# A change to a kernel

A Trainium2 kernel in raw Bass. Each change is traced through the code before it is run; then its result is given, and at the end why.

## The inputs

From the reference program:

~~~python
D_MODEL = 1024
BATCH = 1
SEQ = 512
DEPTH = 2
N_CONV_LAYERS = DEPTH // 2
N_ATTN_LAYERS = DEPTH - N_CONV_LAYERS
CONV_WIDTH = 3
HEAD_DIM = 64
N_HEADS = D_MODEL // HEAD_DIM
BRANCHES = ((128, 1), (512, 4), (2048, 16))
N_BRANCHES = len(BRANCHES)
Q_WIDTH = N_BRANCHES * N_HEADS * HEAD_DIM
D_FF = -(-8 * D_MODEL // (3 * 256)) * 256
ROPE_THETA = 10000.0
RMS_EPS = 1e-6
NEG_INF = -1e30
DEPTH_2 = 1
D_MIX = D_MODEL
N_Q_HEADS = 8
N_KV_HEADS = 2
Q_PER_KV = N_Q_HEADS // N_KV_HEADS
D_ATTN = N_Q_HEADS * HEAD_DIM
D_CONV = D_MIX - D_ATTN
CONV_WIDTH_2 = 31
WINDOW = 128
BLOCK = 128
N_BUCKETS = 32
MAX_EXACT = N_BUCKETS // 2
MAX_DISTANCE = 128
D_FF_2 = int(math.ceil(8 * D_MODEL / 3 / 256) * 256)
EPS = 1e-6
D_Q = N_Q_HEADS * HEAD_DIM
D_KV = N_KV_HEADS * HEAD_DIM
D_IN = D_Q + 2 * D_KV + 2 * D_CONV
_drawn_inputs = setup_inputs
def setup_inputs(seed=0):
    out = dict(first_inputs(seed))
    for name, value in second_inputs(seed + 1).items():
        if name != "x":
            out[name + "_2"] = value
    return out
def setup_inputs(seed=0):
    import zlib
    import numpy as np
    out = dict(_drawn_inputs(seed))
    spreads = {}
    factors = {'ffn_post_g_2': 3.055, 'conv_dw_b_2': 3.68, 'conv_ln_b_2': 7.568, 'attn_sinks_2': 8.0}
    for name, (base, spread) in spreads.items():
        noise = np.random.default_rng([zlib.crc32(name.encode()), seed]).standard_normal(out[name].shape)
        drawn = base * np.exp(spread * noise) if base else spread * noise
        out[name] = __import__('jax').numpy.asarray(drawn.astype(out[name].dtype))
    for name, factor in factors.items():
        out[name] = (out[name] * factor).astype(out[name].dtype)
    return out
~~~

## The kernel

This version passes the check below. Parts that the changes do not touch are left out, as marked.

~~~python
import itertools
import math
from contextlib import ExitStack
import numpy as np
import concourse.bass as bass
from concourse import mybir
F32 = mybir.dt.float32
F32R = mybir.dt.float32r
BF16 = mybir.dt.bfloat16
I32 = mybir.dt.int32
ACT = mybir.ActivationFunctionType
ALU = mybir.AluOpType
AX = mybir.AxisListType
P = 128
S = 512
# ... lines 16 to 21 left out
EPS = 1e-6
NEG = -1e30
TAPS1 = 3
# ... lines 25 to 32 stand in the diff
GROUP = 9
WARM = 13
FIRST_WARM = 11
MOVE = 8 * 16
PIECES = [(0, 1), (1, 2), (2, 4), (4, 6), (6, 8)]
# ... lines 38 to 47 left out
DIAG2 = IN2 + 7
OUT2A = DIAG2 + 2
PW2 = OUT2A + 2
# ... lines 51 to 66 left out
CDW = 0
CDB = CDW + TAPS2 * CB
# ... lines 69 to 74 left out
KEPT = [(), (1, 2, 3), (1, 2, 3), (), (1, 2, 3), ()]
# ... lines 76 to 87 left out
HALVES = [slice(0, S // 2), slice(S // 2, S)]
PLAIN = 4
Q = S
QB11, QT1, QT3, QT2, QB22, QB21, QT4 = range(7)
RAW_OF = {QB11: 0, QT4: 1, QB22: 2, QB21: 3}
FS2, FS3, FS4, FS1 = range(4)
FORM_UNITS = FC - PLAIN
# ... lines 95 to 115 left out
class SelfOrder:
    def __init__(self, eng, sem):
        self.eng, self.sem, self.n, self.i, self.per = eng, sem, 0, None, 0
    def mark(self, ins):
        ins.then_inc(self.sem, 1)
        self.n += 1
# ... lines 122 to 143 left out
def interleaved(units, chunks):
    done = 0
    for n, (pair, names) in enumerate(GROUP_STEPS):
# ... lines 147 to 167 left out
def program(nc, x_t, pos, w_all, par, par2, masks, ident_c, zr_c, rel, onehot, skew, h_save, out_t):
    ctx = ExitStack()
    with ctx:
        cursor = [-(-nc.sbuf_base // 32) * 32]
        def sb(name, shape, dt=F32, at=None):
            size = int(np.prod(shape[1:])) * (2 if dt == BF16 else 4)
            if at is None:
                at = cursor[0]
                cursor[0] += -(-size // 32) * 32
            assert at + size <= nc.sbuf_usable_end, (name, at + size)
            return nc.alloc_sbuf_tensor_at(name, shape, dt, offset=at)
        def sem(name):
            return ctx.enter_context(nc.semaphore(name))
        h_at = cursor[0]
        h = sb("h", [P, KC, S])
        w_raw = [sb(f"w_raw{p}", [P, UNIT]) for p in range(2)]
# ... lines 184 to 188 left out
        part = sb("part", [P, KC, S], at=x_hi_at)
# ... lines 190 to 192 left out
        region = cursor[0]
# ... lines 194 to 199 left out
        forms_at = cursor[0] + 14336
# ... lines 201 to 211 left out
        K16 = KC * S * 4
# ... lines 213 to 232 left out
        u2 = sb("u2", [P, CB, S + 32], at=u2_at)
        c2_at = u2_at + CB * (S + 32) * 4
        c2 = sb("c2", [P, CB, S], at=c2_at)
        bias2 = sb("bias2", [P, 8, 256], at=c2_at + CB * S * 4)
        par2_s = sb("par2_s", [P, P2COLS], at=c2_at + CB * S * 4 + 8192)
# ... lines 238 to 248 left out
        ones = sb("ones", [P, P])
# ... lines 250 to 252 left out
        ACC, TMP, RQ = 0, 3, 5
# ... lines 254 to 260 left out
        pt2 = sb("pt2", [P, 4, S], at=work_at)
        nm0, nm0r, nm, c0, c0n, cm, cdiff = (st[:, 0:8], st[:, 8:16], st[:, 16:24], st[:, 24:32],
                                      st[:, 32:40], st[:, 40:72], st[:, 72:80])
# ... lines 264 to 272 stand in the diff
        pos_i = sb("pos_i", [P, S], I32, at=region + 4096)
        ang = sb("ang", [P, S], at=region + 6144)
        turn = sb("turn", [P, S], I32, at=region + 8192)
        mask_f = sb("mask_f", [P, 3 * P], at=region + 10240)
        bank = [ctx.enter_context(nc.psum_tensor(f"bank{i}", [P, S], F32)) for i in range(8)]
        w_landed = [sem(f"w_landed{p}") for p in range(2)]
        w_rounded = sem("w_rounded")
        w_split = sem("w_split")
        unit_done = sem("unit_done")
# ... lines 282 to 366 left out
        b_trans = sem("b_trans")
        b_ptcopy = sem("b_ptcopy")
        b_av = sem("b_av")
# ... lines 370 to 377 stand in the diff
        rl2_ready = sem("rl2_ready")
        b_prob_dve = sem("b_prob_dve")
        part_done = sem("part_done")
# ... lines 381 to 423 left out
        def _(sp):
            for n in range(len(PIECES)):
                for p in range(2):
                    sp.dma_start(w_raw[p][:, piece(n)], w_all[p][:, piece(n)]).then_inc(
                        first_second if n == 0 and p else first_landed[n], 16)
                if n >= 2:
                    first, last = PIECES[n]
                    sp.dma_start(h[:, first:last, :], x_t[first:last].rearrange("m p s -> p m s")).then_inc(first_x[n], 16)
# ... lines 432 to 435 left out
            with sp.Fori(1, UNITS // 2) as i:
                for p in range(2):
                    sp.wait_ge(w_split, 2 * i + (p - 1))
                    sp.dma_start(w_raw[p][:], w_all[2 * i + p]).then_inc(w_landed[p], 16)
            sp.wait_ge(w_split, UNITS - 2)
            sp.dma_start(w_raw[0][:], w_all[UNITS - 1]).then_inc(w_landed[0], 16)
            for n, (hf, first, last) in enumerate(END_PARTS):
                sp.wait_ge(end_ready, n + 1)
                sp.dma_start(out_t[first:last, :, HALVES[hf]].rearrange("m p s -> p m s"),
                             h[:, first:last, HALVES[hf]]).then_inc(out_written, 16)
            sp.wait_ge(out_written, 16 * len(END_PARTS))
        @block.gpsimd
        def _(pool):
            pool.memset(ones[:], 1.0).then_inc(consts_ready, 1)
# ... lines 450 to 455 left out
            pool.wait_ge(unit_done, IN2)
            pool.dma_start(par2_s[:], par2).then_inc(par2_loaded, 16)
            pool.wait_ge(unit_done, IN2 + 2)
# ... lines 459 to 464 stand in the diff
            def round_unit(u, i=None, per=0):
                round_start(u, i, per)
                round_parts(u, parts_of(u), True)
            def round_start(u, i=None, per=0):
                p = u % 2
                act.wait_ge(w_landed[p], run(i, 8 * per, 16 * (u // 2)))
# ... lines 471 to 476 left out
            def round_parts(u, parts, last):
                for part, g in parts:
                    ins = nc.scalar.activation(w_hi[slot(u)][:, part], w_raw[u % 2][:, part], ACT.Copy,
                                               scale=1.0 if g is None else g)
                if last:
                    ins.then_inc(w_rounded, 1)
            def round_piece(u, n):
                if n == 0:
                    act.wait_ge(w_landed[u % 2], 16 * (u // 2))
# ... lines 486 to 490 left out
            def post_norm(t):
                for i, m in enumerate(Y_ORDER[t]):
# ... lines 493 to 500 left out
                    if t == 3:
                        dst = y_sq[:, i, :]
                    else:
                        dst = work[:, ACC if i == 0 else 1 + i % 2, :]
                    square = bank[bank_of_y(t, m)] if m in IN_PSUM[t] else y[:, m, :]
                    for c in [slice(0, S)] if i < KC - 1 else HALVES:
                        nc.scalar.activation(dst[:, c], square[:, c], ACT.Square).then_inc(ysq_done, 1)
# ... lines 508 to 517 left out
            def pre_norm_hi(t, m, c=slice(0, S)):
                scale = 1.0 if PRE_GAIN[t] is None else gain(PRE_GAIN[t] + m)
                nc.scalar.activation(x_hi[:, m, c], h[:, m, c], ACT.Copy, scale=scale).then_inc(xhi_done, 1)
            def pre_norm_square(t, m):
                nc.scalar.activation(sq[:, m, :], h[:, m, :], ACT.Square).then_inc(xsq_done, 1)
            def pre_norm_scaled(t, m):
                nc.scalar.activation(x_f[:, m, :], h[:, m, :], ACT.Copy, scale=gain(PRE_GAIN[t] + m)).then_inc(x_scaled, 1)
# ... lines 525 to 545 left out
            def ffn(fi, t, u0, ev):
                def silu(pair, i=None, per=2):
                    act.wait_ge(ff_made, run(i, per, 11 * fi + pair))
                    nc.scalar.activation(work[:, 2:4, :], work[:, 0:2, :], ACT.Silu).then_inc(silu_done, 1)
                def forms():
                    act.wait_ge(unit_done, u0 + 2)
                    for n, (src, dst) in enumerate(((1, FS2), (2, FS3), (0, FS1), (3, FS4))):
                        act.wait_ge(x_formed, 4 * fi + (2, 3, 3, 4)[n])
                        nc.scalar.activation(form_hi[dst][:], x_sum[src][:], ACT.Copy,
                                             scale=-1.0 if dst == FS2 else 1.0).then_inc(form_rounded, 1)
                def round_quarter(l, q, i=None):
                    p, f = (u0 + l) % 2, l % 2
                    src = w_sum[f][:, quarter(q)] if q in (QT1, QT3, QT2) else w_raw[p][:, quarter(RAW_OF[q])]
                    nc.scalar.activation(f_hi[f][:, quarter(q)], src,
                                         ACT.Copy).then_inc(w_rounded if q == QT4 else q_rounded, 1)
# ... lines 561 to 571 left out
                def summed_quarters(l, i=None):
                    count = 3 * FORM_UNITS * fi + 3 * (l - PLAIN)
# ... lines 574 to 585 left out
                def keep(l, k, i=None):
                    n = l - PLAIN
                    main, _, side = form_banks(l)
# ... lines 589 to 684 left out
            for l in range(12):
                if l == 5:
                    for n, dst in enumerate((sin_t, cos_t)):
                        act.wait_ge(angle_ready, n + 1)
                        nc.scalar.activation(dst[:], (work[:, 4, :], work[:, 5, :])[n], ACT.Sin).then_inc(trig_done, 1)
                    nc.scalar.preload_act_table_set("natural_log_exp_and_others")
                if l % 3 == 2:
                    for m in range(2):
                        b = 2 * (l // 3) + m
                        act.wait_ge(mixf_ready, b + 1)
                        nc.scalar.activation(mix_hi[:, b, :], cg[:, m, :], ACT.Copy).then_inc(mixhi_done, 1)
# ... lines 696 to 708 left out
            def attend(group, pair, name):
                def cnt(per, n):
                    return pair_count(group, pair, per, n)
                if name[0] == "S":
                    for it, a in itertools.product(SCORED[name], range(2)):
                        act.wait_ge(at_negmax, cnt(16, 2 * it + a + 1))
                        part = p_slot(it, a)[:, P if it == 0 else 0:256]
                        n = 2 * (it % 4) + a
                        nc.scalar.activation(part, part, ACT.Exp, scale=-1.0,
                                             bias=(nm0 if it < 4 else nm)[:, n:n + 1]).then_inc(at_exp, 1)
# ... lines 719 to 751 left out
            def mix_hi_block(b):
                act.wait_ge(at_out, 2 * b + 3)
                nc.scalar.activation(mix_hi[:, b, :], o_t[:, b, :], ACT.Copy).then_inc(mixhi_done, 1)
# ... lines 755 to 759 left out
            for n, (pair, names) in enumerate(GROUP_STEPS):
# ... lines 761 to 769 left out
                if fill and fill[0] == 0 and fill[2]:
# ... lines 771 to 775 left out
                    nc.scalar.activation(part[:, m, :], bank[2 + m % 2][:], ACT.Copy).then_inc(fill_saved, 1)
# ... lines 777 to 782 left out
            post_norm(3)
            pre_norm(3)
            ffn(1, 3, FFN_B, EV_FFN_B)
# ... lines 786 to 803 stand in the diff
                act.wait_ge(b_negmax, t + 1)
                x = p2s[t % 2]
                for hh in range(8):
                    nc.scalar.activation(x[:, hh, lo:256], x[:, hh, lo:256], ACT.Exp, scale=-1.0,
                                         bias=nm2s[t % 2][:, hh:hh + 1],
                                         accum_out=l2s[t % 2][:, hh:hh + 1]).then_inc(b_exp, 1)
                nc.scalar.activation(es2s[t % 2], es2s[t % 2], ACT.Exp).then_inc(b_exp, 1)
            def tile_hi(t):
                act.wait_ge(b_av, t + 1)
                nc.scalar.activation(mix_hi[:, 0:4, t * P:(t + 1) * P],
                                     bank[6][:].rearrange("p (b c) -> p b c", b=4),
                                     ACT.Copy).then_inc(mixhi_done, 1)
            act.wait_ge(v_turned, 1)
            nc.scalar.activation(v2[:].rearrange("p t c -> p (t c)"), bank[4][:], ACT.Copy).then_inc(v2_ready, 1)
            exponentials(0)
            for t in range(4):
                lo = P if t == 0 else 0
                act.wait_ge(rl2_ready, t + 1)
                x = p2s[t % 2]
                for hh in range(DVE_HEADS[t], 8):
# ... lines 824 to 829 stand in the diff
                    if n == 2 and t in (1, 2):
                        if t == 1:
                            act.wait_ge(w_landed[OUT2A % 2], 16 * (OUT2A // 2))
# ... lines 833 to 841 stand in the diff
                    nc.scalar.activation(dst, bank[4 + n % 2][:].rearrange("p (h k) -> p h k", h=2)[:, :, lo:256],
                                         ACT.Copy).then_inc(b_ptcopy, 1)
                if t < 3:
                    exponentials(t + 1)
                tile_hi(t)
            round_unit(OUT2A + 1)
            def save_part(n):
                act.wait_ge(part_done, n + 1)
                nc.scalar.activation(y[:, 4 + n, :], bank[2 + n % 2][:], ACT.Copy).then_inc(part_saved, 1)
            for n in range(2):
                save_part(n)
            for b in range(CB):
                act.wait_ge(ln_cent, b + 1)
                nc.scalar.activation(ln_squares[:, 2 * b:2 * b + 2, :].rearrange("p a n -> p (a n)"),
                                     c2[:, b, :], ACT.Square).then_inc(ln_sq, 1)
# ... lines 857 to 861 left out
            for b in range(CB):
                act.wait_ge(ln_scaled, b + 1)
                nc.scalar.activation(c2[:, b, :], c2[:, b, :], ACT.Silu, bias=par2_s[:, LNB + b:LNB + b + 1],
                                     scale=par2_s[:, LNG + b:LNG + b + 1]).then_inc(z_done, 1)
                act.wait_ge(z_done, b + 1)
                nc.scalar.activation(x_hi[:, b, :], c2[:, b, :], ACT.Copy).then_inc(zhi_done, 1)
            nc.scalar.preload_act_table_set("natural_log_exp_and_others")
            round_unit(OUT2B)
            for m in range(4):
# ... lines 871 to 874 left out
                nc.scalar.activation(mix_hi[:, 4 + m, :], bank[m][:], ACT.Copy).then_inc(mixhi_done, 1)
# ... lines 876 to 882 left out
            def end_square(hf, m):
                act.wait_ge(end_done, 7 * hf + m + 1)
                if m == 0:
                    dst, src = work[:, ACC, :], bank[0][:]
                else:
# ... lines 888 to 892 left out
                    dst, src = work[:, row, HALVES[half]], bank[m][:, HALVES[hf]]
                nc.scalar.activation(dst, src, ACT.Square).then_inc(end_sq, 1)
# ... lines 895 to 914 left out
        def _(dve):
            order = SelfOrder(dve, dve_order)
            v = nc.vector
            def rest_unit(u, i=None, per=0):
                p = u % 2
                dve.wait_ge(w_rounded, run(i, per, u + 1))
                rest_parts(u, parts_of(u), True)
            def rest_piece(u, n):
                if n == 0:
                    dve.wait_ge(w_rounded, u + 1)
# ... lines 925 to 928 left out
            def rest_parts(u, parts, last):
# ... lines 930 to 936 left out
                if last:
                    ins.then_inc(w_split, 1)
# ... lines 939 to 969 left out
            def post_norm(t):
# ... lines 971 to 975 left out
                def weights_rest(i):
                    if t < 5 and i in pieces:
# ... lines 978 to 980 left out
                        first, last = pieces[i]
# ... lines 982 to 1016 left out
            def residual(t, m, c=slice(0, S)):
                src = bank[m][:, c] if m in KEPT[t] else y[:, m, c]
# ... lines 1019 to 1045 left out
            def ffn(fi, t, u0, ev):
# ... lines 1047 to 1079 left out
                def w_sums(l, i=None):
# ... lines 1081 to 1083 left out
                    count = 3 * FORM_UNITS * fi + 3 * n
# ... lines 1085 to 1090 left out
                    both = slice(Q * QT1, Q * QT3 + Q)
# ... lines 1092 to 1098 left out
                def split_quarters(l, step, i=None):
# ... lines 1100 to 1109 left out
                    src = (raw[:, quarter(0)], w_sum[f][:, cols], raw[:, 2 * Q:4 * Q], raw[:, quarter(RAW_OF[QT4])])[step]
                    v.tensor_tensor(f_lo[f][:, cols], src, f_hi[f][:, cols].bitcast(F32),
                                    ALU.subtract).then_inc(w_split if step == 3 else q_split, 1)
                def out_crossed(l, i=None):
                    n, at = l - PLAIN, 4 * (l % 2)
                    first, mixed, side, crossed = kept[l % 2]
# ... lines 1116 to 1228 left out
            def rotary_angles():
                order.link(v.tensor_copy(work[:, 3, :], pos_i[:]))
                order.link(v.tensor_scalar(ang[:], work[:, 3, :], gain(INV_FREQ), None, ALU.mult))
                for n in range(2):
                    r = work[:, 4 + n, :]
                    order.link(v.tensor_scalar(turn[:], ang[:], 1.0 / (2 * math.pi), 0.25 * n, ALU.mult, ALU.add))
                    src = ang[:]
                    for part in (TWO_PI_1, TWO_PI_2, TWO_PI_3):
                        order.link(v.scalar_tensor_tensor(r, turn[:], -part, src, ALU.mult, ALU.add))
                        src = r
# ... lines 1239 to 1242 left out
            for l in range(12):
# ... lines 1244 to 1257 left out
                elif l % 3 == 1:
# ... lines 1259 to 1267 left out
                    for tap in range(TAPS1):
                        for m in range(2):
                            w = gain(CONVW + tap * KC + 2 * g3 + m)
                            src = u1[:, m, tap:tap + S]
# ... lines 1272 to 1316 left out
            def rotate_second(lam, b, group):
                br, is_k = lam // 2, lam % 2
                f = 1.0 if is_k else HD ** -0.5
                dst = [qk_next[:, 4 * br + 2 * is_k + n, :] for n in range(2)]
                if br:
                    dst = [d.rearrange("p (r n) -> p n r", r=4) for d in dst]
# ... lines 1323 to 1330 left out
            def take_v(br, t, src):
                src = src.rearrange("p (a c d) -> p a c d", a=2, c=2)
                col = r_col[:, (4 if br == 0 else 0) + t:(4 if br == 0 else 0) + t + 1]
                dst = v1s[br][:, t, :, :].rearrange("p a (c d) -> p a c d", c=3)[:, :, 0:3:2, :]
# ... lines 1335 to 1347 left out
            def attend(group, pair, name):
# ... lines 1349 to 1372 left out
                elif name[0] == "T":
# ... lines 1374 to 1376 left out
                    for a in range(2):
# ... lines 1378 to 1380 left out
                        if it < 4:
                            c = (256 - lo) // P
                            src = bank[4 + a][:, lo:256].rearrange("p (c i r) -> p c r i", c=c, r=4)
                            dst = pt[:, a, lo:256].rearrange("p (c r i) -> p c r i", c=c, r=4)
# ... lines 1385 to 1390 left out
                elif name == "FACTOR":
                    dve.wait_ge(at_c0, cnt(1, 1))
                    for j in range(4):
                        rows = slice(32 * j, 32 * j + 32)
                        dst = cm[rows, :].rearrange("p (r j a) -> p r j a", r=4, j=4)[:, :, j, :]
# ... lines 1396 to 1406 left out
                elif name == "OUT":
                    for a in range(2):
# ... lines 1409 to 1411 left out
                        dst = o_t[rows, blk, :].rearrange("p (n r) -> p r n", r=4)
# ... lines 1413 to 1461 left out
            def mix_lo_block(b):
                dve.wait_ge(mixhi_done, KC + b + 1)
                v.tensor_tensor(mix_lo[:, b, :], o_t[:, b, :], mix_hi[:, b, :].bitcast(F32),
                                ALU.subtract).then_inc(mix_ready, 1)
# ... lines 1466 to 1470 left out
            for n, (pair, names) in enumerate(GROUP_STEPS):
                if n == 31:
                    dve.wait_ge(at_av, 16 * KC)
                    dve.wait_ge(w_rounded, FFN_B + 2)
# ... lines 1475 to 1477 left out
                if n >= 28:
                    last = (1, 3, 4)[min(n - 28, 2)]
                    if n == 28:
                        dve.wait_ge(w_rounded, FFN_B + 1)
# ... lines 1482 to 1485 left out
                elif n == 16:
                    dve.wait_ge(w_rounded, ATT_OUT + 3)
# ... lines 1488 to 1492 left out
                elif n in LATE_QUARTERS:
                    q = LATE_QUARTERS.index(n)
                    if q == 0:
                        dve.wait_ge(w_rounded, ATT_OUT + 4)
                    rest_parts(ATT_OUT + 3, quarters(ATT_OUT + 3)[q:q + 1], q == 3)
                if FILL_B <= n < FILL_B + KC and n != 25:
                    for m in (5, 6) if n == 26 else (n - FILL_B,):
# ... lines 1500 to 1504 left out
                        v.tensor_tensor(part[:, m, :], part[:, m, :], bank[2 + m % 2][:],
# ... lines 1506 to 1513 left out
            transition(4)
            dve.wait_ge(par2_loaded, 16)
# ... lines 1516 to 1532 stand in the diff
                    src = u2[:, b, tap:tap + S]
                    if tap == 0:
                        ins = v.tensor_scalar(c2[:, b, :], src, w, par2_s[:, CDB + b:CDB + b + 1], ALU.mult, ALU.add)
                    else:
                        order.wait(1)
                        ins = v.scalar_tensor_tensor(c2[:, b, :], src, w, c2[:, b, :], ALU.mult, ALU.add)
                    order.mark(ins)
            def conv_signal():
                order.wait()
                v.tensor_copy(st[:, 64:65], st[:, 0:1]).then_inc(conv_ready, 1)
            for l in range(7):
                dve.wait_ge(unit_done, IN2 + l + 1)
                b = banks_of(l)
                if l in (0, 2):
                    if l:
                        order.wait()
                    order.mark(scaled(work[:, 0, :], b[0][:]))
# ... lines 1550 to 1553 left out
                elif l in (4, 5):
                    order.mark(scaled(q2[:, 2 * (l - 4), :], b[0][:]))
                    scaled(q2[:, 2 * (l - 4) + 1, :], b[1][:]).then_inc(evac, 1)
# ... lines 1557 to 1566 stand in the diff
                    for m in range(2):
                        dve.wait_ge(sig_done, l + m)
                        ins = v.tensor_tensor(u2[:, l - 1 + m, TAPS2 - 1:TAPS2 - 1 + S], work[:, m, :],
                                              work[:, 4 + m, :], ALU.mult)
                        if l == 3 and m == 1:
                            ins.then_inc(gated, 1)
                        else:
                            order.mark(ins)
                    order.wait()
# ... lines 1576 to 1584 stand in the diff
                x, nm2 = p2s[t % 2], nm2s[t % 2]
                dve.wait_ge(b_scores, t + 1)
                for hh in range(8):
# ... lines 1588 to 1592 left out
                v.tensor_tensor(es2s[t % 2], par2_s[:, SINK:SINK + 8], nm2, ALU.add).then_inc(b_negmax, 1)
            def tile_lo(t):
                dve.wait_ge(mixhi_done, 2 * KC + t + 1)
                cols = slice(t * P, (t + 1) * P)
                v.tensor_tensor(mix_lo[:, 0:4, cols], bank[6][:].rearrange("p (b c) -> p b c", b=4),
                                mix_hi[:, 0:4, cols].bitcast(F32), ALU.subtract).then_inc(mix_ready, 1)
            dve.wait_ge(bias_loaded, 16 * 8)
            logits(0)
            conv_taps(4)
            for t in range(4):
# ... lines 1603 to 1611 left out
                    v.tensor_scalar(x[:, hh, lo:256], x[:, hh, lo:256], rl2[:, hh:hh + 1], None,
                                    ALU.mult).then_inc(b_prob_dve, 1)
                if t < 3:
# ... lines 1615 to 1630 stand in the diff
                                       ALU.mult, ALU.add).then_inc(ln_cent, 1)
            total = ln_squares[:, 0:2, :].rearrange("p a n -> p (a n)")
            for b in range(1, CB):
# ... lines 1634 to 1638 left out
            rest_unit(PW2)
            dve.wait_ge(ln_r, 1)
            for b in range(CB):
                dve.wait_ge(ln_cent, b + 1)
                dve.wait_ge(ln_sq, b + 1)
                v.tensor_tensor(c2[:, b, :], c2[:, b, :], work[:, 5, :], ALU.mult).then_inc(ln_scaled, 1)
            for b in range(CB):
                dve.wait_ge(zhi_done, b + 1)
                v.tensor_tensor(x_lo[:, b, :], c2[:, b, :], x_hi[:, b, :].bitcast(F32), ALU.subtract).then_inc(z_ready, 1)
            rest_unit(OUT2B)
            for m in range(4):
                dve.wait_ge(mixhi_done, 2 * KC + 4 + m + 1)
                v.tensor_tensor(mix_lo[:, 4 + m, :], bank[m][:], mix_hi[:, 4 + m, :].bitcast(F32),
                                ALU.subtract).then_inc(mix_ready, 1)
# ... lines 1653 to 1695 left out
        def _(pe):
            mm = nc.tensor.matmul
            def products(out, w, hi, lo, start, stop, flip=False, **kw):
                pairs = ((w[0], hi), (w[0], lo), (w[1], hi))
                for n, (a, b) in enumerate(pairs):
                    ins = mm(out, b if flip else a, a if flip else b,
                             start=start and n == 0, stop=stop and n == 2, **kw)
                return ins
            def weights(u, at, n=P):
                return w_hi[slot(u)][:, at:at + n], w_lo[slot(u)][:, at:at + n]
# ... lines 1706 to 1713 left out
            def unit(u, l, ev, i=None, per=0, hi=None, lo=None):
                pe.wait_ge(w_split, run(i, per, u + 1))
# ... lines 1716 to 1987 left out
            def attend(group, pair, name):
                def cnt(per, n):
                    return pair_count(group, pair, per, n)
                if name[0] == "S":
                    first = int(name[1])
# ... lines 1993 to 2013 left out
                elif name[0] == "T":
                    it = int(name[1])
                    k = ITEM_ORDER[it]
                    for a in range(2):
# ... lines 2018 to 2021 left out
                        src = p_slot(it, a)
# ... lines 2023 to 2081 left out
            for g in range(1, 4):
# ... lines 2083 to 2085 left out
                for kind, x, step in interleaved(6, 16):
                    if kind == "step":
                        attend(g - 1, x, step)
                    elif kind == "chunk":
                        if step == 0:
                            pe.wait_ge(w_split, u0 + x + 1)
# ... lines 2092 to 2106 left out
            def fill_bank(stage, m, half):
                if stage == 0:
                    if (m, half) == (0, 0):
                        pe.wait_ge(mix_ready, KC + 6)
                    if m == 0:
                        pe.wait_ge(w_split, ATT_OUT + half + 1)
                    if m >= 2:
                        pe.wait_ge(fill_saved, m - 1)
                    first = half
                else:
                    if m == 0:
                        pe.wait_ge(w_split, ATT_OUT + 3)
# ... lines 2119 to 2122 left out
                    first = 2
# ... lines 2124 to 2130 left out
            for n, (pair, names) in enumerate(GROUP_STEPS):
# ... lines 2132 to 2141 left out
                if n == 28:
                    pe.wait_ge(w_split, ATT_OUT + 4)
                    pe.wait_ge(mix_ready, 2 * KC - 1)
                    pe.wait_ge(at_negmax, 16 * KC)
                if 28 <= n < 30:
                    m = n - 28
                    products(bank[m][:], weights(ATT_OUT + 3, m * P), mix_hi[:, 6, :], mix_lo[:, 6, :], True, False)
            for m in range(2, KC):
# ... lines 2150 to 2155 left out
                products(bank[m][:], weights(ATT_OUT + 3, m * P), mix_hi[:, 6, :], mix_lo[:, 6, :], True, False)
# ... lines 2157 to 2160 left out
            seam_units(4, IN2)
            for l in range(2, 7):
                if l == 3:
# ... lines 2164 to 2178 stand in the diff
                if t:
                    pe.wait_ge(b_logits, t)
                for b in range(4):
                    for kv in range(2):
                        rows_ = slice(HD * kv, HD * kv + HD)
                        at = (b % 2) * 256
# ... lines 2185 to 2198 stand in the diff
            for t in range(4):
                for rd in range(2):
                    if t or rd:
                        pe.wait_ge(b_ptcopy, 4 * t + 2 * rd)
                    for hh in range(4 * rd, 4 * rd + 4):
# ... lines 2204 to 2206 left out
                            pe.wait_ge(b_prob, 8 * t - sum(DVE_HEADS[:t + 1]) + hh + 1)
                        for c in range(1 if t == 0 else 0, 2):
                            ins = nc.tensor.transpose(bank[4 + hh % 4 // 2][:, (hh % 2) * 256 + c * P:(hh % 2) * 256 + c * P + P],
# ... lines 2210 to 2216 stand in the diff
                    if hh % 4 == 0:
                        pe.wait_ge(b_ptcopy, 4 * t + 2 * (hh // 4) + 2)
                    kv = hh // 4
                    for c in range(1 if t == 0 else 0, 2):
                        out = bank[6][HD * (hh % 2):HD * (hh % 2) + HD, (hh // 2) * P:(hh // 2 + 1) * P]
                        at = (hh % 2) * 256 + c * P
                        ins = mm(out, v2[:, t - 1 + c, kv * HD:(kv + 1) * HD], pt2[:, hh // 2, at:at + P],
                                 start=c == (1 if t == 0 else 0), stop=c == 1)
                ins.then_inc(b_av, 1)
# ... lines 2226 to 2233 stand in the diff
                    n = 2 * c + kk
                    ins = products(bank[b][:], weights(OUT2A + c, kk * D + m * P), mix_hi[:, n, :], mix_lo[:, n, :],
                                   start and kk == 0, m >= 4 and c == 1 and kk == 1)
# ... lines 2237 to 2243 stand in the diff
                attention_rows(0, m, m - 2, True)
            pe.wait_ge(w_split, OUT2A + 2)
# ... lines 2246 to 2258 stand in the diff
            for m in (6, 7):
                attention_rows(1, m, m - 4, False).then_inc(part_done, 1)
            attention_rows(1, 0, OUT2_BANK[0], False)
            pe.wait_ge(ln_sqsum, CB - 1)
            mm(bank[1][:], ones[:], ln_squares[:, 0:2, :].rearrange("p a n -> p (a n)"), start=True,
# ... lines 2264 to 2267 left out
            pe.wait_ge(w_split, PW2 + 1)
            pe.wait_ge(ln_r, 1)
            pe.wait_ge(part_saved, 4)
            for k in range(CB):
                pe.wait_ge(zhi_done, k + 1)
                if k == CB - 1:
                    pe.wait_ge(z_ready, CB)
                    for m in range(4):
                        products(bank[m][:], weights(PW2, k * C2 + m * P), x_hi[:, k, :], x_lo[:, k, :],
# ... lines 2277 to 2285 left out
            pe.wait_ge(w_split, OUT2B + 1)
# ... lines 2287 to 2307 left out
def weight_units(a):
    r256 = np.arange(256)
    units = []
# ... lines 2311 to 2323 left out
    halves = np.concatenate([np.arange(32) + HD * j + HALF * n for n in range(2) for j in range(4)])
    q_width = 3 * D
    for hg in range(4):
        for br in range(3):
            base = br * D + 256 * hg
            units.append(columns_unit(a["w_q"][0], base + halves))
            units.append(columns_unit(a["w_kv"], base + halves))
        units.append(columns_unit(a["w_kv"], q_width + 256 * hg + r256))
        dilated = np.concatenate([q_width + br * D + 256 * hg + r256 for br in (1, 2)])
        units += np.split(columns_unit(a["w_kv"], dilated), 2, axis=1)
    units += rows_units(a["w_o"][0])
    ffn(gu[1][:, :D_FF], gu[1][:, D_FF:], a["ffn_w_down"][1])
    w = a["w_in_2"]
    for g in range(2):
        units.append(columns_unit(w, 768 + 256 * g + r256))
        units.append(columns_unit(w, 768 + C2 + 256 * g + r256))
    r64 = np.arange(HD)
    for g in range(2):
# ... lines 2342 to 2351 stand in the diff
    units += out_rows[2:]
    ffn(a["w_gate_2"], a["w_up_2"], a["w_down_2"])
    assert len(units) == UNITS
    return np.stack(units)
def constants():
    q, k = np.arange(P)[:, None], np.arange(P)[None, :]
    no = np.float32(NEG)
    prev = np.where(k >= q, 0, no)
    causal = np.where(k <= q, 0, no)
    residue = np.where((k <= q) & (k % 4 == q % 4), 0, no)
    masks = np.concatenate([prev, causal, residue], 1).astype(np.float32)
    ident = np.eye(P, dtype=np.float32)
    zr = (np.arange(P + 3)[None, :] == 4 * (q % 32) + 3).astype(np.float32)
    onehot = np.zeros((33, 384), np.float32)
# ... lines 2366 to 2373 left out
    return masks, ident, zr, onehot, np.tile(inv_freq, 4)[:, None]
# ... lines 2375 to 2408 left out
~~~

## The check

Each version is built for the chip and then run in the instruction-level simulator with its race detector on. The run must end, and the outputs must be finite and agree with the reference within bounds. A version can fail by a data race, a semaphore race, a deadlock, NaN or inf, wrong values, a read of memory that it has not written, or a refusal by the build. The simulator fills memory that was never written with NaN and refuses most reads of bytes that still belong to an earlier tile.

## Change 1, to the kernel above

~~~diff
--- before.py
+++ after.py
@@ -25,8 +25,12 @@
 TAPS2 = 31
 C2 = 512
 CB = C2 // P
-PE_BLOCK = CB - 1
-PE_TAPS = [16, 15]
+PE_BLOCKS = [2, 3]
+SHIFTS = 4
+GROUPS = 4
+OCTETS = 8
+LONG = S + SHIFTS * (OCTETS - 1)
+PITCH = S + 32
 DVE_HEADS = [2, 2, 2, 4]
 OUT2_BANK = [4, 5, 6, 7, 0, 1, 2, 3]
 UNIT = 2048
@@ -264,9 +268,13 @@
         nm2s, l2s, es2s = [[st[:, at + 8 * n:at + 8 * n + 8] for n in range(2)] for at in (0, 16, 32)]
         nsink, rl2 = st[:, 48:56], st[:, 56:64]
         ln_squares = p2s[0]
-        PADDED = TAPS2 - 1 + S
-        u_hi = sb("u_hi", [P, PADDED], F32R, at=region + K16 + 4 * S * 4)
-        u_lo = sb("u_lo", [P, PADDED], F32R, at=region + 2 * K16 + 4 * S * 4)
+        free = c2_at + CB * S * 4 + 8192 + 640
+        shifted_at = [[at, at + PITCH * 4] for at in (region + K16 + 4 * S * 4, region + 2 * K16 + 4 * S * 4, free)]
+        shifted_at.append([at + 2 * PITCH * 4 for at, _ in shifted_at[:2]])
+        assert free + 2 * PITCH * 4 <= forms_at + 4 * 8192
+        w_diagonal = [sb(f"w_diagonal{n}", [P, UNIT // 2], at=h_at + (4 + (DIAG2 + n) % 2) * UNIT * 4) for n in range(2)]
+        shifted = [[sb(f"shifted{g}_{n}", [P, PITCH], at=shifted_at[g][n]) for n in range(2)] for g in range(GROUPS)]
+        shifted_both = [sb(f"shifted_both{g}", [P, 2, PITCH], at=shifted_at[g][0]) for g in range(3)]
         rel_s = sb("rel_s", [P, 8], at=region)
         onehot_s = sb("onehot_s", [P, 384], at=region + 64)
         erow = sb("erow", [P, 384], at=region + 2048)
@@ -370,8 +378,7 @@
         sig_done = sem("sig_done")
         conv_ready = sem("conv_ready")
         gated = sem("gated")
-        uhi_done = sem("uhi_done")
-        ulo_done = sem("ulo_done")
+        shifted_landed = sem("shifted_landed")
         pe_conv_taken = sem("pe_conv_taken")
         v_turned = sem("v_turned")
         v2_ready = sem("v2_ready")
@@ -459,6 +466,16 @@
             for n in range(8):
                 flat = skew[n].rearrange("q x -> (q x)")[127:127 + P * 383]
                 pool.dma_start(bias2[:, n, :], flat.rearrange("(q x) -> q x", x=383)[:, 0:256]).then_inc(bias_loaded, 16)
+            pool.wait_ge(gated, 1)
+            for g in (3, 0, 1, 2):
+                for s in range(SHIFTS):
+                    src, dst = slice(32 * g, 32 * g + 32), slice(32 * s, 32 * s + 32)
+                    if g < 3:
+                        pool.dma_start(shifted_both[g][dst, :, 0:LONG], u2[src, PE_BLOCKS[0]:PE_BLOCKS[1] + 1, s:s + LONG]).then_inc(
+                            shifted_landed, 16)
+                    else:
+                        for n, b in enumerate(PE_BLOCKS):
+                            pool.dma_start(shifted[g][n][dst, 0:LONG], u2[src, b, s:s + LONG]).then_inc(shifted_landed, 16)
         @block.scalar
         def _(act):
             order = SelfOrder(act, act_order)
@@ -786,18 +803,29 @@
             down(1, DOWN_B)
             post_norm(4)
             pre_norm(4)
+            def diagonal_unit(n):
+                u = DIAG2 + n
+                act.wait_ge(w_landed[u % 2], 16 * (u // 2))
+                act.wait_ge(unit_done, u - 1)
+                act.wait_ge(w_split, u)
+                for part, done in ((slice(0, UNIT // 4), w_rounded), (slice(UNIT // 4, UNIT // 2), w_split)):
+                    nc.scalar.activation(w_diagonal[n][:, part], w_raw[u % 2][:, part], ACT.Copy).then_inc(done, 1)
+            def conv_taken(n):
+                act.wait_ge(unit_done, DIAG2 + n + 1)
+                b = PE_BLOCKS[n]
+                nc.scalar.activation(c2[:, b, :], bank[7][:], ACT.Identity,
+                                     bias=par2_s[:, CDB + b:CDB + b + 1]).then_inc(pe_conv_taken, 1)
             act.wait_ge(par2_loaded, 16)
             for l in range(7):
                 if l in (1, 3):
                     for m in range(2):
                         act.wait_ge(evac, EV_IN2 + l + 1)
                         nc.scalar.activation(work[:, 4 + m, :], work[:, 2 + m, :], ACT.Sigmoid).then_inc(sig_done, 1)
-                if l > 1:
+                if 1 < l < 5:
                     round_unit(IN2 + l + 2)
+                elif l >= 5:
+                    diagonal_unit(l - 5)
                 if l == 4:
-                    act.wait_ge(gated, 1)
-                    nc.scalar.activation(u_hi[:], u2[:, PE_BLOCK, 0:PADDED],
-                                         ACT.Copy).then_inc(uhi_done, 1)
                     nc.scalar.preload_act_table_set("natural_log_exp_and_others")
             def exponentials(t):
                 lo = P if t == 0 else 0
@@ -824,6 +852,8 @@
                     act.wait_ge(b_exp, 9 * t + hh + 1)
                     nc.scalar.activation(x[:, hh, lo:256], x[:, hh, lo:256], ACT.Copy,
                                          scale=rl2[:, hh:hh + 1]).then_inc(b_prob, 1)
+                if t == 1:
+                    conv_taken(0)
                 if t:
                     act.wait_ge(b_av, t)
                 for n in range(4):
@@ -833,9 +863,7 @@
                             act.wait_ge(unit_done, OUT2A - 1)
                         round_parts(OUT2A, [(slice(UNIT // 2 * (t - 1), UNIT // 2 * t), None)], t == 2)
                     elif n == 2 and t == 3:
-                        act.wait_ge(unit_done, DIAG2 + 2)
-                        nc.scalar.activation(c2[:, PE_BLOCK, :], bank[7][:], ACT.Identity,
-                                             bias=par2_s[:, CDB + PE_BLOCK:CDB + PE_BLOCK + 1]).then_inc(pe_conv_taken, 1)
+                        conv_taken(1)
                     if n % 2 == 0:
                         act.wait_ge(b_trans, 2 * t + n // 2 + 1)
                     dst = pt2[:, n, :].rearrange("p (h k) -> p h k", h=2)[:, :, lo:256]
@@ -1516,17 +1544,7 @@
             order.mark(v.tensor_scalar(nsink, par2_s[:, SINK:SINK + 8], -1.0, None, ALU.mult))
             order.wait()
             dve.wait_ge(xr_ready, 5)
-            taps = [(n // 2, n % 2) for n in range(19)]
-            first = [(tap, 0) for tap in range(10, TAPS2)]
-            second = [(tap, 1) for tap in range(9, TAPS2)]
-            third = [(tap, 2) for tap in range(TAPS2)]
-            beside = third[:2] + [x for n in range(6) for x in (second[n], third[2 + 2 * n], third[3 + 2 * n])]
-            beside += third[14:15]
-            for pair in zip(first, beside):
-                taps += pair
-            for pair in zip(second[6:], third[15:]):
-                taps += pair
-            assert sorted(taps) == [(tap, b) for tap in range(TAPS2) for b in range(3)]
+            taps = [(n // 2, n % 2) for n in range(2 * TAPS2)]
             def conv_taps(n):
                 for tap, b in [taps.pop(0) for _ in range(min(n, len(taps)))]:
                     w = par2_s[:, CDW + tap * CB + b:CDW + tap * CB + b + 1]
@@ -1557,10 +1575,11 @@
                 else:
                     order.mark(scaled(k2[:], b[0][:]))
                     scaled(work[:, 0, :], b[1][:]).then_inc(evac, 1)
-                if 1 < l < 6:
+                if 1 < l < 5:
                     rest_unit(IN2 + l + 2)
                 if l == 1:
                     order.mark(v.memset(u2[:, :, 0:TAPS2 - 1], 0.0))
+                    order.mark(v.memset(u2[:, :, TAPS2 - 1 + S:], 0.0))
                 if l in (1, 3):
                     dve.wait_ge(evac, EV_IN2 + l)
                     order.wait()
@@ -1576,9 +1595,6 @@
                 if 1 <= l < 5:
                     conv_taps((8, 11, 10, 11)[l - 1])
                 elif l == 5:
-                    dve.wait_ge(uhi_done, 1)
-                    v.tensor_tensor(u_lo[:], u2[:, PE_BLOCK, 0:PADDED], u_hi[:].bitcast(F32),
-                                    ALU.subtract).then_inc(ulo_done, 1)
                     conv_taps(3)
             def logits(t):
                 lo = P if t == 0 else 0
@@ -1615,16 +1631,14 @@
                     logits(t + 1)
                 if t:
                     tile_lo(t - 1)
-                if t in (0, 3):
-                    rest_unit(OUT2A if t else DIAG2 + 1)
-                conv_taps((4, 8, 9, 4)[t])
+                if t == 3:
+                    rest_unit(OUT2A)
+                conv_taps((4, 5, 6, 0)[t])
                 if t == 2:
                     conv_signal()
+            assert not taps
             tile_lo(3)
-            conv_taps(7)
             rest_unit(OUT2A + 1)
-            conv_taps(len(taps))
-            conv_signal()
             dve.wait_ge(ln_sum, 1)
             for b in range(CB):
                 v.scalar_tensor_tensor(c2[:, b, :], bank[0][:], -1.0 / C2, c2[:, b, :],
@@ -2164,15 +2178,21 @@
                     pe.wait_ge(xr_ready, 5)
                 unit(IN2 + l, l, EV_IN2)
             pe.wait_ge(evac, EV_IN2 + 6)
-            diagonals = [(n, j) for n in range(2) for j in range(PE_TAPS[n])]
+            octets = [(n, m) for n in range(2) for m in range(OCTETS)]
             def conv_pe(count):
-                for n, j in [diagonals.pop(0) for _ in range(count)]:
-                    tap = PE_TAPS[0] * n + j
-                    if j == 0:
-                        pe.wait_ge(w_split, DIAG2 + n + 1)
-                    ins = products(bank[7][:], weights(DIAG2 + n, j * P), u_hi[:, tap:tap + S], u_lo[:, tap:tap + S],
-                                   tap == 0, tap == TAPS2 - 1)
-                    if j == PE_TAPS[n] - 1:
+                for n, m in [octets.pop(0) for _ in range(count)]:
+                    u = DIAG2 + n
+                    if m == 0:
+                        pe.wait_ge(w_split, u + 1)
+                        if n:
+                            pe.wait_ge(pe_conv_taken, 1)
+                        else:
+                            pe.wait_ge(shifted_landed, 16 * 5 * SHIFTS)
+                    for g in range(GROUPS):
+                        at = 32 * (GROUPS * m + g)
+                        ins = mm(bank[7][32 * g:32 * g + 32, :], w_diagonal[n][:, at:at + 32],
+                                 shifted[g][n][:, SHIFTS * m:SHIFTS * m + S], start=m == 0, stop=m == OCTETS - 1)
+                    if m == OCTETS - 1:
                         ins.then_inc(unit_done, 1)
             def scores2(t):
                 lo = P if t == 0 else 0
@@ -2185,14 +2205,12 @@
                         ins = mm(bank[2 * kv + b // 2][:, at + lo:at + 256], q2[rows_, b, t * P:(t + 1) * P],
                                  k2[rows_, (t - 1) * P + lo:(t + 1) * P], start=True, stop=True)
                 ins.then_inc(b_scores, 1)
-            pe.wait_ge(ulo_done, 1)
-            conv_pe(2)
             pe.wait_ge(evac, EV_IN2 + 7)
             scores2(0)
             for t in range(4):
                 ins = nc.tensor.transpose(bank[4][:, t * P:(t + 1) * P], work[:, 0, t * P:(t + 1) * P], ident[:])
             ins.then_inc(v_turned, 1)
-            conv_pe(3)
+            conv_pe(2)
             scores2(1)
             conv_pe(3)
             pe.wait_ge(v2_ready, 1)
@@ -2210,7 +2228,7 @@
                                                       p2s[t % 2][:, hh, c * P:(c + 1) * P], ident[:])
                     ins.then_inc(b_trans, 1)
                     if t < 3:
-                        conv_pe(2)
+                        conv_pe(2 if t == 1 and rd == 0 else 1)
                 if t:
                     pe.wait_ge(mix_ready, 2 * KC + t)
                 for hh in range(8):
@@ -2226,8 +2244,8 @@
                 if t < 2:
                     scores2(t + 2)
                 if t < 3:
-                    conv_pe((4, 4, 3)[t])
-            assert not diagonals
+                    conv_pe((1, 2, 1)[t])
+            assert not octets
             pe.wait_ge(b_logits, 4)
             def attention_rows(c, m, b, start):
                 for kk in range(2):
@@ -2237,7 +2255,7 @@
                 return ins
             pe.wait_ge(w_split, OUT2A + 1)
             pe.wait_ge(mix_ready, 2 * KC + 4)
-            pe.wait_ge(pe_conv_taken, 1)
+            pe.wait_ge(pe_conv_taken, 2)
             for m in range(4):
                 attention_rows(0, m, OUT2_BANK[m], True)
             for m in (4, 5):
@@ -2246,13 +2264,12 @@
             for m in (4, 5):
                 attention_rows(1, m, m - 2, False).then_inc(part_done, 1)
             pe.wait_ge(conv_ready, 1)
-            for b in (PE_BLOCK, 0):
-                mm(bank[0][:], ones[:], c2[:, b, :], start=b == PE_BLOCK, stop=False)
+            for b in (CB - 1, 0):
+                mm(bank[0][:], ones[:], c2[:, b, :], start=b == CB - 1, stop=False)
             for m in (6, 7):
                 pe.wait_ge(part_saved, m - 5)
                 ins = attention_rows(0, m, m - 4, True)
             ins.then_inc(unit_done, 1)
-            pe.wait_ge(conv_ready, 2)
             for b in (1, 2):
                 ins = mm(bank[0][:], ones[:], c2[:, b, :], start=False, stop=b == 2)
             ins.then_inc(ln_sum, 1)
@@ -2342,10 +2359,13 @@
         heads = (2 * g, 2 * g + 4, 2 * g + 1, 2 * g + 5)
         units.append(columns_unit(w, np.concatenate([HD * x + r64 for x in heads])))
     units.append(columns_unit(w, 512 + r256))
-    diagonals = np.zeros((2, P, PE_TAPS[0], P), np.float32)
-    for tap in range(TAPS2):
-        diagonals[tap // PE_TAPS[0], np.arange(P), tap % PE_TAPS[0], np.arange(P)] = a["conv_dw_2"][tap, PE_BLOCK * P:]
-    units += list(diagonals.reshape(2, P, UNIT))
+    for b in PE_BLOCKS:
+        diagonal = np.zeros((SHIFTS, 32, UNIT // 32, 32), np.float32)
+        for tap in range(TAPS2):
+            for g in range(GROUPS):
+                first = b * P + 32 * g
+                diagonal[tap % SHIFTS, np.arange(32), GROUPS * (tap // SHIFTS) + g, np.arange(32)] = a["conv_dw_2"][tap, first:first + 32]
+        units.append(diagonal.reshape(P, UNIT))
     out_rows = rows_units(a["w_out_2"])
     units += out_rows[:2]
     units.append(columns_unit(a["w_conv_pw_2"], np.arange(C2)))
~~~

### Trace

1. The diff in order.
 - Constants: `PE_BLOCKS = [2, 3]`, 4 shifts, 4 groups, 8 octets, `LONG` = 512+28 = 540, `PITCH` = 544.
 - Buffers: `u_hi`/`u_lo` go; `shifted`, `shifted_both` and `w_diagonal` are placed by address.
 - Semaphores: `uhi_done`/`ulo_done` go; `shifted_landed` comes.
 - GpSimd: shifted copies of `u2`.
 - ScalarE: `diagonal_unit`, `conv_taken`; the `u_hi` copy goes.
 - VectorE: only blocks 0 and 1 are convolved; a tail memset is added; two `rest_unit` calls and the second `conv_signal` go.
 - TensorE: octets replace diagonals in bank 7; `pe_conv_taken` rises to 2; `conv_ready` 2 goes.
 - Host: diagonals are repacked.

2. Arithmetic of the packing. Host row 32s+c, column block 4*(tap//4)+g, holds the weight of channel 32g+c for s = tap%4. TensorE reads `at = 32 * (GROUPS * m + g)`, largest 32*31 = 992, so 1024 columns = `UNIT // 2` suffice. `shifted[g][n]` row 32s+c, column x holds `u2[32g+c, b, s+x]`; moving column 4m+j gives u2 at 4m+s+j, tap 4m+s. This is the wanted sum. Tap 31 (m=7, s=3) has weight zero.

3. Could the zero weight meet NaN? m=7 reads columns 28..539, all inside `LONG`. At s=3 the source runs 3..542. Data ends at 541; column 542 is covered by the new `v.memset(u2[:, :, TAPS2 - 1 + S:], 0.0)`, and `u2` has 544 columns. All 128 rows are filled by four shifts of 32.

4. DMA count. Groups 0, 1, 2 issue one DMA per shift (12), group 3 two per shift (8): 20, or 320. TensorE waits `16 * 5 * SHIFTS` = 320, the full total, so the sharing hazard the Trainium skill's DMA page describes for partial counts does not arise. Source and destination are both [32, 2, 540] or [32, 540], and partitions move only through dim 0.

5. Does `gated` cover block 2 and the memsets? The memsets are marked at l=1 and followed by `order.wait()`. Block 2 is written at l=3, m=0 with only a mark, then m=1 carries `gated`. Both are on VectorE, a strict FIFO queue by the Trainium skill's TensorE page, and the increment is on the later instruction. The printed k2/`evac` pair has the same shape: k2 is marked, and the next instruction's `evac` is what TensorE waits on. Both rely on FIFO completion on one engine, which the strict FIFO supports.

6. Space. Group 0 has bytes region+24576 to +28928, and group 3 n=0 follows to +31104; the n=1 side is the same 16384 higher. Each stays below the next 16384-byte boundary. The first 8192 bytes fit the live `mix_*[:, 0:4]`, and blocks 4..7 are written only after the pointwise unit. That these are the mix buffers is in left-out lines. Group 2 sits after `par2_s`, 640 bytes allowed: CDW 124 + CDB 4 + norms 8 + sinks 8 = 144 columns = 576 bytes; `P2COLS` itself is not printed. An assertion bounds the upper end.

7. `w_diagonal`: `h` is 16384 bytes, two `w_raw` 8192 each, so h_at + 4*8192 is the next buffer, presumably `w_hi[0]`, and index 5 `w_hi[1]`. The declaration is left out. Both operands are F32, legal for TensorE, N=512 fits one bank. Output starts 0/32/64/96 are the column tiles the skill allows; each `start` clears only its own quadrant of bank 7, so four open groups do not harm one another.

8. Unit bookkeeping. VectorE splits IN2+4, +5, +6 at l=2,3,4, leaving `w_split` at IN2+7 = DIAG2. ScalarE at l=5 waits `w_split` ≥ DIAG2, `unit_done` ≥ DIAG2-1 (unit DIAG2-2, same slot, finished), then raises `w_rounded` and `w_split`. At l=6 it waits `unit_done` ≥ DIAG2 and repeats. Can VectorE's later `w_split` increment be unordered with ScalarE's? `rest_unit(OUT2A)` waits `w_rounded` ≥ OUT2A+1, raised by ScalarE afterwards. Ordered in both directions.

9. Raw buffers: the load of unit u waits `w_split` ≥ u-1. OUT2A = DIAG2+2 overwrites DIAG2's raw after DIAG2+1, which the second half of the ScalarE copy signals. No read is left over.

10. TensorE counts: 2+3 = 5 octets before the loop; t=0 adds 1+1+1 = 8, finishing n=0; t=1 adds 2+1+2 = 13; t=2 adds 1+1+1 = 16. `assert not octets` holds.

11. Deadlock at t=1? `conv_taken(0)` needs `unit_done` DIAG2+1, raised at the end of TensorE's t=0 after `scores2(2)`, which needs `b_logits` 2 from VectorE's `logits(1)` at its t=0; that needs scores issued before. TensorE's t=0 needs ScalarE's t=0 copies, already issued. At t=1, rd=0, TensorE waits `pe_conv_taken` 1; ScalarE issues that before waiting `b_av` and `b_trans`. No cycle. OUT2A rounding at t=1 waits `unit_done` DIAG2+1, now also reached.

12. Second half: n=1 finishes at the end of TensorE's t=2; `conv_taken(1)` is at ScalarE's t=3, n=2. Bank 7 is read in between and reused only after `pe.wait_ge(pe_conv_taken, 2)`. Unit n=1 cannot overwrite bank 7 before block 2 is taken, because of the wait in step 11.

13. Early waits: the first octet needs the DMAs, which need `gated` (VectorE l=3) and the earlier bias DMAs; none needs later TensorE work in the printed lines. Removing `ulo_done` leaves score banks guarded by `evac, EV_IN2 + 7`.

14. VectorE taps: 62 in all. 8+11+10+11+3 = 43, +4 = 47, +4+5+6 = 62. `assert not taps` holds and `conv_signal` at t=2 covers them all. Alternating blocks put the same block two marks back, which `order.wait(1)` closes.

15. Layer norm: TensorE sums c2 blocks 3, 0, 1, 2 after `pe_conv_taken` 2 and `conv_ready` 1. VectorE's centring follows `ln_sum`, hence also ScalarE's writes of blocks 2 and 3. Dropping `conv_ready` 2 matches the dropped increment. Bias is added once in `conv_taken`, as `CDB + b`.

16. Weighing. No printed line yields a fault. The riskiest new access is the read of the shifted copies, closed by the wait for 320, with the overlay addresses the remaining uncertainty since their neighbours are left out. The forecast is that it passes.

Verdict before the run: it passes the check (chance of passing: 80 in 100).

### Result

The version read memory that it had not written, or went out of bounds.

~~~text
RuntimeError: Attempt to read data for sbuf tensor shifted0_0_147 (id: 104) accessed memory that's potentially conflicting with
  - shifted_both0_155 (line 182, 
~~~

## Trying a fix

The message refuses a read of tensor `shifted0_0_147` (id 104) because its bytes potentially conflict with `shifted_both0_155`; the "line 182" stands with the latter, and the text is cut there. `shifted[0][0]` and `shifted_both[0]` are both placed at `shifted_at[0][0]`. GpSimd fills groups 0 to 2 through `shifted_both[g][dst, :, 0:LONG]`, so the bytes belong to that tensor. TensorE then reads them as `shifted[g][n]`, which no instruction wrote. The added `shifted` and `shifted_both` declarations give one range two owners. A repair must write and read each range of bytes through one tensor. Turning `shifted` into views of `shifted_both` cures groups 0, 1 and 2 at the declaration and keeps the DMA count. Group 3 and `w_diagonal` already use one name for writing and reading.

~~~diff
--- before.py
+++ after.py
@@ -274,6 +274,7 @@
         assert free + 2 * PITCH * 4 <= forms_at + 4 * 8192
         w_diagonal = [sb(f"w_diagonal{n}", [P, UNIT // 2], at=h_at + (4 + (DIAG2 + n) % 2) * UNIT * 4) for n in range(2)]
-        shifted = [[sb(f"shifted{g}_{n}", [P, PITCH], at=shifted_at[g][n]) for n in range(2)] for g in range(GROUPS)]
         shifted_both = [sb(f"shifted_both{g}", [P, 2, PITCH], at=shifted_at[g][0]) for g in range(3)]
+        shifted = [[both[:, n, :] for n in range(2)] for both in shifted_both]
+        shifted.append([sb(f"shifted3_{n}", [P, PITCH], at=shifted_at[3][n]) for n in range(2)])
         rel_s = sb("rel_s", [P, 8], at=region)
         onehot_s = sb("onehot_s", [P, 384], at=region + 64)
~~~

Groups 0 to 2 now have one tensor each for the DMA write and the matmul read, and block n of the view starts at the old address, `PITCH * 4` bytes apart. Addresses, the 320 count and all waits stay as they were. Slicing a view again is a form the kernel already uses. The remaining risk is a fault that the early stop hid, such as an overlay on a live neighbour or a numerical bound; the trace found none in the printed lines. Chance of passing: 80 in 100.

The patched version passed the check.

The pass confirms that matching the reader's tensor to the writer's lifts the refusal, and that nothing hidden behind it fails the check; the patched version was not run on a chip. The patch only quieted the check: addresses, instructions and waits are as before, and it gives up no overlap and no part of the change. Group 3 needed no mending.

## Why change 1 failed

The deciding rule comes from the check and the first run's message: bytes belong to the tensor that last wrote them, and most reads through another tensor placed over them, this matmul's among them, are refused, whatever waits stand between. Before the change, `u_hi` and `u_lo` were each written and read under their own name.

By the code a chip would read the same bytes, after the full count of 20 * 16 = 320 that the Trainium skill's DMA page requires, so only the checker objects.

The trace in hindsight. No step took up the name. Step 2 wrote "`shifted[g][n]` row 32s+c, column x holds `u2[32g+c, b, s+x]`", and step 3 "All 128 rows are filled by four shifts of 32". Both treated equal addresses as one tensor. Asking who writes `shifted0_0` under that name gives nobody. Step 16 picked the right access but closed it with the wait for 320, which orders the read and does not change the owner. Its sentence "No printed line yields a fault" is false, since the two declarations, the write and the read are all printed.

Step 5 closes the `gated` question with a strict queue order and a likeness to passing code. FIFO issue alone is not shown there to mean that the earlier write has landed; the patched version keeps those lines and passes. Step 6 omits group 1: it lies at region+40960 to +45312, and only group 3's n=1 part, +45312 to +47488, is "16384 higher" than its n=0 part; group 0's n=1 part is not.

To carry over. When a change lays two separately allocated tensors over the same bytes, list the tensor name of the writer and of the reader for each range; a semaphore wait and equal addresses do not satisfy this simulator, while a view of the written tensor does.
